# A change to a kernel

A Trainium2 kernel in Tile. Each change is traced through the code before it is run; then its result is given, and at the end why.

## The inputs

From the reference program:

~~~python
D_MODEL = 1024
BATCH = 1
SEQ = 512
DEPTH = 1
D_DN = 512
DN_HEADS = 4
DN_HEAD_DIM = 128
CONV_WIDTH = 4
CHUNK = 64
D_ATT = 512
ATT_HEADS = 8
ATT_HEAD_DIM = 64
DILATED_PATTERNS = ((128, 1), (512, 4), (2048, 16))
N_BUCKETS = 32
MAX_DISTANCE = 2048
D_MIX = D_DN + D_ATT
D_IN = 4 * D_DN + 2 * DN_HEADS + 4 * D_ATT
EPS = 1e-6
HEAD_DIM = 64
SWA_HEADS = 8
SWA_KV_HEADS = 2
SWA_GROUP = SWA_HEADS // SWA_KV_HEADS
WINDOW = 128
DIFF_HEADS = 4
DIFF_VDIM = 2 * HEAD_DIM
BLOCK = 128
D_FF = 2816
CONV_WIDTH_2 = 3
RMS_EPS = 1e-6
NEG_INF = -1e30
SWA_Q = SWA_HEADS * HEAD_DIM
SWA_KV = SWA_KV_HEADS * HEAD_DIM
DIFF_QK = DIFF_HEADS * 2 * HEAD_DIM
DIFF_V = DIFF_HEADS * DIFF_VDIM
IN_COLS = SWA_Q + 2 * SWA_KV + 2 * DIFF_QK + DIFF_V + 2 * D_MODEL
_drawn_inputs = setup_inputs
def setup_inputs(seed=0):
    out = dict(first_inputs(seed))
    for name, value in second_inputs(seed + 1).items():
        if name != "x":
            out[name + "_2"] = value
    return out
def setup_inputs(seed=0):
    import zlib
    import numpy as np
    out = dict(_drawn_inputs(seed))
    spreads = {}
    factors = {'q_norm_w': 8.0,
     'k_norm_w': 8.0,
     'norm1_g_2': 8.0,
     'swa_sinks_2': 159.012,
     'diff_lambda_2': 2.68,
     'diff_subln_g_2': 30.997,
     'norm2_g_2': 8.0,
     'conv_b_2': 24.741,
     'final_g_2': 22.953}
    for name, (base, spread) in spreads.items():
        noise = np.random.default_rng([zlib.crc32(name.encode()), seed]).standard_normal(out[name].shape)
        drawn = base * np.exp(spread * noise) if base else spread * noise
        out[name] = __import__('jax').numpy.asarray(drawn.astype(out[name].dtype))
    for name, factor in factors.items():
        out[name] = (out[name] * factor).astype(out[name].dtype)
    return out
~~~

## The kernel

This version passes the check below. Parts that the changes do not touch are left out, as marked.

~~~python
import math
from contextlib import ExitStack
import numpy as np
import concourse.bass as bass
import concourse.tile as tile
from concourse import mybir
from concourse._compat import with_exitstack
F32 = mybir.dt.float32
F32R = mybir.dt.float32r
I32 = mybir.dt.int32
AF = mybir.ActivationFunctionType
OP = mybir.AluOpType
AX = mybir.AxisListType
PSUM = bass.MemoryType.PSUM
DRAM = bass.MemoryType.DRAM
P = 128
T = 512
D = 1024
NB = T // P
KC = D // P
EPS = 1e-6
NEG = -1e30
FF = 2816
NJ = FF // P
WSLOT = 1024
PCOLS = {}
_off = 0
for _n, _w in (("norm_w", 8), ("conv", 48), ("dn_norm", 1), ("qn", 1), ("kn", 1), ("norm1", 8),
               ("subln", 1), ("norm2", 8), ("conv2", 66), ("convb2", 22), ("final", 8), ("b_ada", 48)):
    PCOLS[_n] = (_off, _w)
    _off += _w
NPCOL = _off
RCOLS = {"a_log": (0, 4), "dt": (4, 4), "sinks": (8, 8), "lam": (16, 256)}
NRCOL = 272
CCOLS = {"ident": (0, 128), "tri": (128, 128), "emask": (256, 128), "half": (384, 2), "quad": (386, 4)}
NCCOL = 390
@with_exitstack
def hybrid_kernel(ctx, tc, xT, pcols, rowp, cvec, consts, dmat, relT, onehot, wba, w1, wo1, wada, w2, wbr,
                  wo2, wup, wdn, out, dbg=None):
    nc = tc.nc
    dbg = dbg or {}
    cst = ctx.enter_context(tc.tile_pool(name="cst", bufs=1))
    sp = ctx.enter_context(tc.tile_pool(name="sp", bufs=1))
    wp = ctx.enter_context(tc.tile_pool(name="wp", bufs=1))
    gp = ctx.enter_context(tc.tile_pool(name="gp", bufs=1))
    pp = ctx.enter_context(tc.tile_pool(name="pp", bufs=1, space=PSUM))
    dp = ctx.enter_context(tc.tile_pool(name="dp", bufs=1, space=DRAM))
    NBIG = 39
    NFIL = 11
    NDN = 5
    uid = [0]
    def nm(s):
        uid[0] += 1
        return f"{s}_{uid[0]}"
    def big(name, dt=F32, n=T):
        return gp.tile([P, n], dt, name=nm(name), tag="big", bufs=NBIG)
    def fil(name, dt=F32, n=T):
        return gp.tile([P, n], dt, name=nm(name), tag="fil", bufs=NFIL)
    def small(name, n, bufs=12):
        return sp.tile([P, n], F32, name=nm(name), tag=f"s{n}", bufs=2 if n == 64 else bufs)
    def keep(name, n, dt=F32):
        return cst.tile([P, n], dt, name=name, tag=name, bufs=1)
    def ps_mm():
        return pp.tile([P, T], F32, name=nm("mm"), tag="mm", bufs=3)
    def ps_sc():
        return pp.tile([P, T], F32, name=nm("sc"), tag="sc", bufs=2)
    def ps_tp():
        return pp.tile([P, T], F32, name=nm("tp"), tag="tp", bufs=2)
    def ps_sm():
        return pp.tile([P, T], F32, name=nm("sm"), tag="sm", bufs=1)
    def show(name, ap):
        if name in dbg:
            nc.sync.dma_start(dbg[name], ap)
    mm = nc.tensor.matmul
    V, S, G = nc.vector, nc.scalar, nc.gpsimd
    pc = keep("pc", NPCOL)
    nc.sync.dma_start(pc, pcols)
    cc = keep("cc", NCCOL)
    rw = keep("rw", NRCOL)
    wb = big("wb", n=KC * 32)
    dm = keep("dm", 768)
    rel = cst.tile([33, 8], F32, name="rel")
    ohs = [gp.tile([33, 320], F32, name=nm("oh"), tag="big", bufs=NBIG) for _ in range(2)]
    cv = keep("cv", D)
    ones = keep("ones", P)
    V.memset(ones, 1.0)
    ind = keep("ind", 32)
    V.memset(ind, 0.0)
    V.memset(ind[0:64, 0:1], 1.0)
    V.memset(ind[64:128, 1:2], 1.0)
    def pcol(name, i=0):
        o = PCOLS[name][0] + i
        return pc[:, o:o + 1]
    def pcs(name):
        o, w = PCOLS[name]
        return pc[:, o:o + w]
    def rws(name):
        o, w = RCOLS[name]
        return rw[:, o:o + w]
    def ccs(name):
        o, w = CCOLS[name]
        return cc[:, o:o + w]
    ident = ccs("ident")
    def transpose(o, i):
        nc.tensor.transpose(o, i, ident)
    class Stream:
        def __init__(self):
            self.src = []
            self.done = {}
            self.made = 0
        def add(self, ap, n):
            self.src.append((ap, n))
            return len(self.src) - 1
        def make(self, i, pieces=1):
            ap, n = self.src[i]
            raw = wp.tile([P, WSLOT], F32, name=nm("wr"), tag="wr", bufs=4)
            cuts = [slice(a, a + n // pieces) for a in range(0, n, n // pieces)]
            for sl in cuts:
                nc.sync.dma_start(raw[:, sl], ap[:, sl])
                if pieces > 1:
                    yield
            hi = wp.tile([P, WSLOT], F32R, name=nm("wh"), tag="wh", bufs=5)
            lo = wp.tile([P, WSLOT], F32R, name=nm("wl"), tag="wl", bufs=5)
            self.done[i] = (hi, lo)
            for sl in cuts:
                S.copy(hi[:, sl], raw[:, sl])
                (G if 3 < i < 12 else V).tensor_tensor(lo[:, sl], raw[:, sl], hi[:, sl].bitcast(F32), OP.subtract)
                if pieces > 1:
                    yield
        def get(self, i, ahead=2):
            while self.made < len(self.src) and self.made <= i + ahead:
                for _ in self.make(self.made):
                    pass
                self.made += 1
            return self.done.pop(i)
    ws = Stream()
    i_w1 = [ws.add(w1[i], 1024) for i in range(32)]
    i_wo1 = [ws.add(wo1[i], 1024) for i in range(8)]
    i_w2 = [ws.add(w2[i], 1024) for i in range(14)]
    i_wg, i_wbr = [], []
    for c in range(4):
        i_w2.append(ws.add(w2[14 + c], 1024))
        i_wg += [ws.add(w2[18 + 2 * c + i], 1024) for i in range(2)]
    for m in range(8):
        while len(i_wg) < min(16, 2 * m + 10):
            i_wg.append(ws.add(w2[18 + len(i_wg)], 1024))
        i_wbr.append(ws.add(wbr[m], 1024))
    i_wo2 = [ws.add(wo2[i], 1024) for i in range(8)]
    HALF = NJ // 2
    i_up, i_dn = [], []
    for half in range(2):
        i_up.append([ws.add(wup[half * 2 * HALF + i], 1024) for i in range(2 * HALF)])
        lst = []
        for m in range(KC):
            b = half * HALF * P
            lst.append((ws.add(wdn[m, :, b:b + 6 * P], 6 * P), ws.add(wdn[m, :, b + 6 * P:b + 11 * P], 5 * P)))
        i_dn.append(lst)
    def mm3(ps, hi, lo, xh, xl, start, stop):
        mm(ps, hi, xh, start=start, stop=False)
        mm(ps, hi, xl, start=False, stop=False)
        mm(ps, lo, xh, start=False, stop=stop)
    def proj(ps, wl, acts, n=KC, first=True, last=True, tok=slice(0, T)):
        hi, lo = wl
        for k in range(n):
            mm3(ps[:, tok], hi[:, k * P:(k + 1) * P], lo[:, k * P:(k + 1) * P], acts[k][0][:, tok],
                acts[k][1][:, tok], first and k == 0, last and k == n - 1)
    def split(src, hi, lo, eng=None):
        S.copy(hi, src)
        (eng or V).tensor_tensor(lo, src, hi.bitcast(F32), OP.subtract)
    def newpair(name):
        return big(name + "h", F32R), big(name + "l", F32R)
    def actpair():
        return big("acth", F32R), fil("actl", F32R)
    def rsqrt(dst, src, n):
        t = small("rt", n)
        V.tensor_scalar(dst.bitcast(I32), src.bitcast(I32), -0.5, 1597463007.0, OP.mult, OP.add)
        for _ in range(3):
            V.scalar_tensor_tensor(t, dst, -0.5, dst, OP.mult, OP.mult)
            V.tensor_tensor(t, t, src, OP.mult)
            V.scalar_tensor_tensor(dst, t, 1.5, dst, OP.add, OP.mult)
    def rsqrt_act(dst, src, n):
        t = small("rt", n)
        S.activation(t, src, AF.Sqrt)
        V.reciprocal(dst, t)
        V.scalar_tensor_tensor(t, dst, -0.5, dst, OP.mult, OP.mult)
        V.tensor_tensor(t, t, src, OP.mult)
        V.scalar_tensor_tensor(dst, t, 1.5, dst, OP.add, OP.mult)
    def colsum(sqs, lhs=None, tok=slice(0, T)):
        lhs = ones[:, 0:32] if lhs is None else lhs
        n = len(sqs)
        ps = ps_sm()
        rounds = (n + 3) // 4
        for i, s in enumerate(sqs):
            r, j = divmod(i, 4)
            mm(ps[32 * j:32 * j + 32, tok], lhs, s[:, tok], start=(r == 0), stop=(r == rounds - 1),
               skip_group_check=True)
        sb = big("cs")
        w = 32 * min(n, 4)
        S.copy(sb[0:w, tok], ps[0:w, tok])
        tp = ps_tp()
        for t in range(tok.start // P, tok.stop // P):
            nc.tensor.transpose(tp[:, t * P:t * P + w], sb[0:w, t * P:(t + 1) * P], ident[0:w, 0:w])
        return tp.rearrange("p (t j z) -> p t j z", t=NB, j=4)
    def rowbc(ps, cols, blocks=range(NB)):
        for t in blocks:
            c = cols(t)
            transpose(ps[:, t * P:(t + 1) * P], c.to_broadcast([P, P]) if c.shape[1] == 1 else c)
    xa, x, sqs = [], [], []
    def split_x(c):
        hi, lo = newpair(f"xw{c}")
        S.activation(hi, x[c], AF.Copy, scale=pcol("norm_w", c))
        V.scalar_tensor_tensor(lo, x[c], pcol("norm_w", c), hi.bitcast(F32), OP.mult, OP.subtract)
        xa.append((hi, lo))
        sq = big("sq")
        G.tensor_tensor(sq, x[c], x[c], OP.mult)
        sqs.append(sq)
    first = ws.make(0, 4)
    for c in range(KC):
        if c % 2 == 0:
            next(first)
        t = fil(f"x{c}")
        nc.sync.dma_start(t, xT[:, c, :])
        x.append(t)
    nc.sync.dma_start(cc, consts)
    nc.sync.dma_start(rw, rowp.to_broadcast([P, NRCOL]))
    for c in range(KC):
        if c % 2 == 0:
            next(first)
        split_x(c)
        if c == 3:
            for _ in ws.make(1):
                pass
    for _ in ws.make(2):
        pass
    ws.made = 3
    nc.sync.dma_start(wb, wba)
    nc.sync.dma_start(rel, relT)
    for i in range(2):
        nc.sync.dma_start(ohs[i], onehot[:, i * 320:(i + 1) * 320])
    nc.sync.dma_start(cv, cvec.to_broadcast([P, D]))
    nc.sync.dma_start(dm, dmat)
    tp = colsum(sqs)
    ssum = small("ssum", 4)
    V.tensor_reduce(ssum, tp[:, :, :, 0], AX.X, OP.add)
    ms = small("ms", 4)
    V.tensor_scalar(ms, ssum, 1.0 / D, EPS, OP.mult, OP.add)
    rstd = keep("rstd", 4)
    rsqrt(rstd, ms, 4)
    ps = ps_tp()
    rowbc(ps, lambda t: rstd[:, t:t + 1])
    RST = big("RST")
    V.tensor_copy(RST, ps)
    for c in range(KC):
        V.tensor_scalar(wb[:, c * 32:c * 32 + 8], wb[:, c * 32:c * 32 + 8], pcol("norm_w", c), None, OP.mult)
    ps = ps_sm()
    for c in range(KC):
        j = c % 4
        mm(ps[32 * j:32 * j + 32, :], wb[:, c * 32:(c + 1) * 32], x[c], start=(c < 4), stop=(c >= 4),
# ... lines 259 to 269 left out
    def hb(ap):
        return ap.unsqueeze(2).to_broadcast([P, 4, 4])
    def v44(ap):
        return ap.rearrange("p (h t) -> p h t", h=4)
# ... lines 274 to 302 left out
    ps = ps_sm()
# ... lines 304 to 320 left out
    ct = wp.tile([P, WSLOT], F32, name="ct", tag="wr", bufs=4)
# ... lines 322 to 329 left out
    def adaln(n):
        for i in range(mod_made[0], min(48, mod_made[0] + n)):
            wa = wp.tile([P, WSLOT], F32, name=nm("wa"), tag="wr", bufs=4)
            nc.sync.dma_start(wa, wada[i])
            V.scalar_tensor_tensor(wa, wa, 0.5, cv, OP.mult, OP.mult, accum_out=mod[:, i:i + 1])
            mod_made[0] += 1
            part, last = divmod(i, 8)
            if last == 7:
                sl = slice(8 * part, 8 * part + 8)
                V.tensor_tensor(mod[:, sl], mod[:, sl], pcs("b_ada")[:, sl], OP.add)
                if part == 1:
                    V.scalar_tensor_tensor(a1, scale1, 1.0, pcs("norm1"), OP.add, OP.mult)
                elif part == 2:
                    V.tensor_scalar(hg1, gate1, 0.5, None, OP.mult)
                elif part == 4:
                    V.scalar_tensor_tensor(a2, scale2, 1.0, pcs("norm2"), OP.add, OP.mult)
    scr = dp.tile([8, P, 640], F32, name="scr")
    rows = dp.tile([8, 640], F32, name="rows")
    for i in range(2):
        ps = ps_sm()
        mm(ps[0:8, 0:320], rel, ohs[i], start=True, stop=True)
        fb = gp.tile([8, 320], F32, name=nm("fb"), tag="big", bufs=NBIG)
        V.tensor_copy(fb, ps[0:8, 0:320])
        nc.sync.dma_start(rows[:, i * 320:(i + 1) * 320], fb)
    nc.sync.dma_start(scr.rearrange("h p n -> p h n"), rows.unsqueeze(0).to_broadcast([P, 8, 640]))
    def dn_block(i, ch):
        ps = ps_mm()
        proj(ps, ws.get(i), xa)
        up = gp.tile([P, T + 4], F32, name=nm("up"), tag="up", bufs=2)
        V.memset(up[:, 0:4], 0.0)
        V.tensor_tensor(up[:, 4:4 + T], ps, RST, OP.mult)
        o = PCOLS["conv"][0]
        y = big("y")
        t = big("t")
        def tap(k):
            return up[:, 1 + k:1 + k + T], pc[:, o + k * 12 + ch:o + k * 12 + ch + 1]
        a3, w3 = tap(3)
        S.activation(y, a3, AF.Copy, scale=w3)
        a0, w0 = tap(0)
        S.activation(t, a0, AF.Copy, scale=w0)
        for k in (2, 1):
            ak, wk = tap(k)
            V.scalar_tensor_tensor(y, ak, wk, y, OP.mult, OP.add)
        V.tensor_tensor(y, y, t, OP.add)
        S.activation(t, y, AF.Tanh, scale=0.5)
        V.scalar_tensor_tensor(y, t, 1.0, y, OP.add, OP.mult)
        return y
    def proj_tok(idx, acts, scale, name):
        wl = [ws.get(i, ahead=0) for i in idx]
        res = []
        for t in range(NB):
            ps = ps_mm()
            for k in range(KC):
                hi, lo = wl[k // 2]
                o = (k % 2) * T
                sl = slice(t * P, (t + 1) * P)
                mm(ps, acts[k][0][:, sl], hi[:, o:o + T], start=(k == 0), stop=False)
                mm(ps, acts[k][0][:, sl], lo[:, o:o + T], start=False, stop=False)
                mm(ps, acts[k][1][:, sl], hi[:, o:o + T], start=False, stop=(k == KC - 1))
            o = fil(name)
            if scale is None:
                S.copy(o, ps)
            else:
                S.activation(o, ps, AF.Copy, scale=scale[:, t:t + 1])
            res.append(o)
        return res
    def softmax_block(pr, ps, n, bias, init, Z, M):
        V.tensor_tensor_reduce(pr, ps[:, :n], bias, -1.0, init, OP.add, OP.min, M)
        S.activation(pr, pr, AF.Exp, bias=M, scale=-1.0, accum_out=Z)
    def tri_tiles(name):
        a, b, c = big(name), big(name), big(name, n=256)
        return [b[:, 384:512], c, b[:, 0:384], a]
    QD = nc.sync
    DILP = False
    def halves(t):
        return [t[0:64], t[64:128]]
    def q_pack(hi, lo):
        res = []
        for h in range(2):
            a = big("qp", F32R)
            QD.dma_start(a[0:64].bitcast(F32), halves(hi)[h].bitcast(F32))
            QD.dma_start(a[64:128].bitcast(F32), halves(lo)[h].bitcast(F32))
            res.append((a, halves(hi)[h]))
        return res
    def k_pack(hi, lo):
        res = []
        for h in range(2):
            a = big("kp", F32R)
            for half in halves(a):
                QD.dma_start(half.bitcast(F32), halves(hi)[h].bitcast(F32))
            res.append((a, halves(lo)[h]))
        return res
    def score(ps, q, qs, k, ks):
        n = ks.stop - ks.start
        if q[1] is None:
            mm(ps[:, 0:n], q[0][:, qs], k[0][:, ks], start=True, stop=True)
            return
        mm(ps[:, 0:n], q[0][:, qs], k[0][:, ks], start=True, stop=False)
        mm(ps[:, 0:n], q[1][:, qs], k[1][:, ks], start=False, stop=True)
    def causal_probs(q, k, bias, Z, M):
        pr = tri_tiles("pr")
        for t in reversed(range(NB)):
            n = (t + 1) * P
            ps = ps_sc()
            score(ps, q, blk[t], k, slice(0, max(n, 256)))
            softmax_block(pr[t], ps, n, bias[:, 384 - t * P:384 - t * P + n], 1e38, Z[:, t:t + 1], M[:, t:t + 1])
        return pr
    def causal_transpose(pr):
        pT = tri_tiles("pT")[::-1]
        for kb in range(NB):
            tp = ps_tp()
            for t in range(kb, NB):
                transpose(tp[:, (t - kb) * P:(t - kb + 1) * P], pr[t][:, kb * P:(kb + 1) * P])
            S.copy(pT[kb], tp[:, :(NB - kb) * P])
        return pT
    def scale_probs(pr, Z):
        rz = small("rz", 4)
        V.reciprocal(rz, Z)
        for t in range(NB):
            V.tensor_scalar(pr[t], pr[t], rz[:, t:t + 1], None, OP.mult)
    blk = [slice(c * P, (c + 1) * P) for c in range(4)]
    PITCH = P * P + P
    def c4(ap):
        return ap.rearrange("p (c i) -> p c i", c=4)
    def v24(ap):
        return ap.rearrange("p (h t) -> p h t", h=2)
    def dnt(name, n=T):
        return gp.tile([P, n], F32, name=nm(name), tag="dnt", bufs=NDN)
    def small_t(name, bufs):
        return gp.tile([P, P], F32, name=nm(name), tag=name, bufs=bufs)
    def one(name, n):
        return gp.tile([P, n], F32, name=nm(name), tag=name, bufs=1)
    def new_Yb():
        Yb = one("Yb", 256)[0:64]
        G.memset(Yb, 0.0)
        G.memset(Yb[:, 0:256:17], 1.0)
        return Yb
    dnw = keep("dnw", 1)
    V.tensor_scalar(dnw, pcol("dn_norm"), 0.5, None, OP.mult)
    DQ = nc.sync
    class Group:
        def __init__(self, g):
            self.g = g
            self.yk, self.yq, self.vs, self.E, self.eg, self.U = [], [], [], [], [], []
            self.St = [None] * 2
            self.uscr = dp.tile([8, PITCH], F32, name=f"uscr{g}")
            self.iscr = dp.tile([8, 8, 16, 32], F32, name=f"iscr{g}")
            self.sl = slice(8 * g, 8 * g + 8)
            if g == 0:
                self.Yb = new_Yb()
            self.P1z = P1z
        def col(self, t, h, c):
            return t[:, 8 * self.g + 4 * h + c:8 * self.g + 4 * h + c + 1]
        def keep8(self, name):
            return keep(f"{name}{self.g}", 8)
        def project(self, what, h, idx):
            ch = {"q": 0, "k": 4, "v": 8}[what] + 2 * self.g + h
            y = dn_block(idx, ch)
            if what == "v":
                pt = ps_tp()
                for c in range(4):
                    transpose(pt[:, blk[c]], y[:, blk[c]])
                vt = big("vs")
                for c in range(4):
                    S.activation(vt[:, blk[c]], pt[:, blk[c]], AF.Copy, scale=self.hnk[:, 4 * h + c:4 * h + c + 1])
                self.vs.append(vt)
            else:
                (self.yk if what == "k" else self.yq).append(y)
        def stats(self):
            sq = []
# ... lines 500 to 516 left out
        def decay(self, h):
            pG = ps_tp()
            rowbc(pG, lambda t: self.col(gc, h, t))
            eg = dnt("eg")
            S.activation(eg, pG, AF.Exp)
            E = big("E")
            for c in range(4):
                V.scalar_tensor_tensor(E[:, blk[c]], pG[:, blk[c]], self.col(negc, h, c), ccs("emask"), OP.add, OP.add)
            S.activation(E, E, AF.Exp)
            self.eg.append(eg)
            self.E.append(E)
        def inner(self, h):
# ... lines 529 to 532 left out
            U = big("U")
# ... lines 534 to 543 left out
        def base(self):
            N = one("bn", 256)[0:64]
# ... lines 546 to 550 left out
            def sub(t, r0, c0, s, n):
                return bass.AP(t.tensor, t.offset + r0 * 16 + c0, [list(t.ap[0]), [34 * s, n], [16, s], [1, s]])
            for s in (2, 4, 8):
# ... lines 554 to 556 left out
                W = one("bw", 64)[0:64, 0:n * s * s].rearrange("p (q a k) -> p q a k", q=n, a=s)
                def prod(a, b):
                    for q in range(n):
                        V.tensor_tensor(tmp[:, q], a[:, q].unsqueeze(2).to_broadcast(sh),
                                        b[:, q].rearrange("p b k -> p k b").unsqueeze(1).to_broadcast(sh), OP.mult)
# ... lines 562 to 565 left out
            YX = one("btmp", T)[0:64].rearrange("p (j w i) -> p j w i", j=16, w=2)
# ... lines 567 to 570 left out
            DX = one("bn", 256)
# ... lines 572 to 575 left out
        def quads(self):
            for c in range(8):
                for r in range(4):
                    rows = slice(32 * r, 32 * r + 32)
                    yield c, c // 4, slice((c % 4) * P + 32 * r, (c % 4) * P + 32 * r + 32), rows
        def level0(self):
            YX = one("YX", T)
# ... lines 583 to 585 left out
            YX = YX.rearrange("p (c w j) -> p c w j", c=8, w=2)
# ... lines 587 to 603 left out
        def level1(self):
            YX = self.YX
# ... lines 606 to 609 left out
            X = one("X64", T)[0:64]
# ... lines 611 to 632 left out
            X = X.rearrange("p (c j) -> p c j", c=8)
            S.activation(X[32:64, :, 0:32], p2v[32:64], AF.Copy, scale=-1.0)
            Y = Yd.rearrange("p (c j) -> p c j", c=8)
# ... lines 636 to 640 left out
        def level2(self):
            X, Y = self.X, self.Yd
# ... lines 643 to 655 left out
        def level(self, s):
            (self.level0, self.level1, self.level2)[s]()
        def scan(self, c):
# ... lines 659 to 666 left out
            for h in range(2):
                St = self.St[h]
                R = self.vs[h][:, blk[c]]
# ... lines 670 to 677 left out
            for h in range(2):
                St = self.St[h]
                if c < 3:
# ... lines 681 to 683 left out
                    if c:
                        V.scalar_tensor_tensor(Sn, St, self.col(egl, h, c), pn[:, 0:P], OP.mult, OP.add)
                    else:
                        V.tensor_copy(Sn, pn[:, 0:P])
                po = ps_sm()
# ... lines 689 to 694 left out
        def norm(self):
# ... lines 696 to 710 left out
            for h in range(2):
                pr = ps_tp()
                rowbc(pr, lambda t: ro[:, 4 * h + t:4 * h + t + 1])
                V.scalar_tensor_tensor(self.vs[h], self.vs[h], dnw, pr, OP.mult, OP.mult)
    P1z = one("P1z", 256).rearrange("p (c i) -> p c i", c=8)
# ... lines 716 to 718 left out
    def pj(g, what, h):
        g.project(what, h, next(nxt))
# ... lines 721 to 757 left out
    def qk_pair():
        raws, sq = [], []
        for _ in range(2):
            ps = ps_mm()
            proj(ps, ws.get(next(nxt)), xa)
            r = fil("qr")
            V.tensor_copy(r, ps)
            t = fil("sqf")
            S.activation(t, ps, AF.Square)
            raws.append(r)
# ... lines 768 to 777 left out
        for c in range(2):
            rx = fil("rx")
            S.copy(rx.rearrange("p (t z e) -> p t z e", t=NB, z=2),
                   r3[:, :, 2 * c:2 * c + 2].unsqueeze(3).to_broadcast([P, NB, 2, 64]))
            pr = ps_tp()
            rowbc(pr, lambda t: rx[:, t * P:(t + 1) * P])
            V.scalar_tensor_tensor(raws[c], raws[c], qw8 if c else pcol("kn"), pr, OP.mult, OP.mult)
            if DILP:
                pair = fil("qkh", F32R), fil("qkl", F32R)
                split(raws[c], *pair)
                raws[c] = (q_pack if c else k_pack)(*pair)
            else:
                raws[c] = [(h, None) for h in halves(raws[c])]
        return raws
    def gate2():
        ps = ps_mm()
        proj(ps, ws.get(next(nxt)), xa)
        u = fil("gu")
        V.tensor_tensor(u, ps, RST, OP.mult)
        t = fil("gt")
        S.activation(t, u, AF.Tanh, scale=0.5)
        V.scalar_tensor_tensor(u, t, 1.0, u, OP.add, OP.mult)
        return u
    mixa, mixd = [], []
    def dil_scores(c, k, q):
        prs = []
        for hh in range(2):
# ... lines 805 to 807 left out
            Z = small("Z", 4)
            M = small("M", 4)
# ... lines 810 to 814 left out
    def dil_out(c, prs):
        pT = [causal_transpose(prs[hh]) for hh in range(2)]
        po = ps_sm()
        for kb in range(NB):
            for hh in range(2):
                h = 2 * c + hh
                mm(po[64 * hh:64 * hh + 64, kb * P:T], va[kb][:, h * 64:(h + 1) * 64], pT[hh][kb],
                   start=(kb == 0), stop=(kb == NB - 1), skip_group_check=True)
        y = big("yat")
        S.activation(y, po, AF.Copy, scale=0.5)
        return y
    def gate_dn(h):
        g = (g0, g1)[h // 2]
        o = g.vs[h % 2]
        g2 = gate2()
        G.tensor_tensor(o, o, g2, OP.mult)
        pair = newpair("mixd")
        split(o, *pair)
        mixd.append(pair)
    def gate_att(y):
        g2 = gate2()
        G.tensor_tensor(y, y, g2, OP.mult)
        pair = newpair("mixa")
        split(y, *pair)
        mixa.append(pair)
    k, q = qk_pair()
    prs = dil_scores(0, k, q)
# ... lines 842 to 860 left out
    g1.scan(2)
    g1.scan(3)
    k, q = qk_pair()
    y = dil_out(2, prs)
    prs = dil_scores(3, k, q)
    adaln(4)
    g1.norm()
    gate_dn(2)
    gate_att(y)
    gate_dn(3)
    y = dil_out(3, prs)
    adaln(4)
    gate_att(y)
    mix = mixd + mixa
    HA, HB, FULL = slice(0, 256), slice(256, 512), slice(0, 512)
    def square(dst, src):
        S.activation(dst, src, AF.Square)
    def norm_rows(sq, tok, root):
        tp = colsum(sq, tok=tok)
        t0, t1 = tok.start // P, tok.stop // P
        ssum = small("ssum", 4)
        V.tensor_reduce(ssum[:, t0:t1], tp[:, t0:t1, :, 0], AX.X, OP.add)
        V.tensor_scalar(ssum[:, t0:t1], ssum[:, t0:t1], 1.0 / D, EPS, OP.mult, OP.add)
        r = small("rn", 4)
        root(r[:, t0:t1], ssum[:, t0:t1], t1 - t0)
        ps = ps_tp()
        rowbc(ps, lambda t: r[:, t:t + 1], range(t0, t1))
        return ps
    def modnorm(a, b, res):
        def go(xs, ps, c, tok):
            t = big("hn")
            V.scalar_tensor_tensor(t[:, tok], xs[c][:, tok], a[:, c:c + 1], ps[:, tok], OP.mult, OP.mult)
            while len(res) <= c:
                res.append(newpair("h"))
            hi, lo = res[c]
            S.activation(hi[:, tok], t[:, tok], AF.Identity, bias=b[:, c:c + 1])
            V.scalar_tensor_tensor(lo[:, tok], t[:, tok], b[:, c:c + 1], hi[:, tok].bitcast(F32), OP.add, OP.subtract)
        return go
    def residual(n, tail, matmuls, evac, load, norm, root=rsqrt):
        xs, sq = [None] * n, [None] * n
        held = {}
        def block(m, tok):
            pm = ps_mm()
            matmuls(pm, m, tok, held)
            evac(xs[m][:, tok], pm[:, tok], m)
            square(sq[m][:, tok], xs[m][:, tok])
        def start(m):
            xs[m] = load(m)
            sq[m] = big("sq")
        for m in range(n - tail):
            start(m)
            block(m, FULL)
        ps = None
        for i, tok in enumerate((HA, HB)):
            for j, m in enumerate(range(n - tail, n)):
                if i == 0:
                    start(m)
                block(m, tok)
                if i:
                    for c in range(j * n // tail, (j + 1) * n // tail):
                        norm(xs, ps, c, HA)
            ps = norm_rows(sq, tok, root)
        for c in range(n):
            norm(xs, ps, c, HB)
        return xs
    def load_x(m):
        t = big("x1")
        nc.sync.dma_start(t, xT[:, m, :])
        return t
    def simple_matmuls(idx, acts):
        def go(ps, m, tok, held):
            if m not in held:
                held[m] = ws.get(idx[m])
            proj(ps, held[m], acts, tok=tok)
        return go
    ha = []
    x1 = residual(KC, 5, simple_matmuls(i_wo1, mix), lambda x, ps, m: V.tensor_tensor(x, x, ps, OP.add), load_x,
                  modnorm(a1, shift1, ha))
    show("x1", x1[0])
    xscr = dp.tile([KC, P, T], F32, name="xscr")
    for m in range(KC):
        nc.sync.dma_start(xscr[m], x1[m])
    lamt = small("lamt", 64)
    lsum = small("lsum", 2)
    lv = rws("lam").rearrange("p (a d) -> p a d", a=4)
    for i in range(2):
        V.scalar_tensor_tensor(lamt, lv[:, 2 * i], 1.0, lv[:, 2 * i + 1], OP.mult, OP.mult,
                               accum_out=lsum[:, i:i + 1])
    S.activation(lsum, lsum, AF.Exp)
    lam_init = 0.8 - 0.6 * math.exp(0.0)
    nlam = keep("nlam", 1)
    V.tensor_tensor(nlam, lsum[:, 1:2], lsum[:, 0:1], OP.subtract)
    V.tensor_scalar(nlam, nlam, -lam_init, None, OP.add)
    def plain_split(idx, scale=1.0):
        ps = ps_mm()
        proj(ps, ws.get(idx), ha)
        hi, lo = fil("ph", F32R), fil("pl", F32R)
        S.activation(hi, ps, AF.Copy, scale=scale)
        V.scalar_tensor_tensor(lo, ps, scale, hi.bitcast(F32), OP.mult, OP.subtract)
        return hi, lo
    def plain(idx, name, scale=None):
        ps = ps_mm()
        proj(ps, ws.get(idx), ha)
        o = fil(name)
        if scale is None:
            S.copy(o, ps)
        else:
            S.activation(o, ps, AF.Copy, scale=scale)
        return o
    show("ha0", ha[0][0].bitcast(F32))
    vd = proj_tok(i_w2[0:4], ha, None, "vd")
    od, sqd = [], []
    def diff_scores(h, q, k):
        bias = big("bd")
        G.tensor_scalar(bias, dm[:, 0:512], -(2.0 ** (-2.0 * (h + 1))), None, OP.mult)
        prs, Zs = [], []
        for m in range(2):
            Z = small("Z", 4)
            M = small("M", 4)
            hs = slice(64 * m, 64 * m + 64)
            prs.append(causal_probs(q[m], k[m], bias, Z, M))
            rz = small("rz", 4)
            V.reciprocal(rz, Z)
            Zs.append(rz)
        c1 = small("c1", 4)
        V.tensor_scalar(c1, Zs[1], nlam, None, OP.mult)
        for t in range(NB):
            V.tensor_scalar(prs[1][t], prs[1][t], c1[:, t:t + 1], None, OP.mult)
            V.scalar_tensor_tensor(prs[0][t], prs[0][t], Zs[0][:, t:t + 1], prs[1][t], OP.mult, OP.add)
        return prs[0]
    def diff_out(h, pr):
        pt = causal_transpose(pr)
        po = ps_sm()
        for kb in range(NB):
            mm(po[:, kb * P:T], vd[kb][:, h * P:(h + 1) * P], pt[kb],
               start=(kb == 0), stop=(kb == NB - 1), skip_group_check=True)
        o = big("od")
        V.tensor_copy(o, po)
        s = big("sq")
        S.activation(s, po, AF.Square)
        od.append(o)
        sqd.append(s)
    pend = None
    for h in range(4):
        kdh = k_pack(*plain_split(i_w2[4 + 2 * h]))
        qdh = q_pack(*plain_split(i_w2[5 + 2 * h], 0.125))
        adaln(2)
        if pend is not None:
            diff_out(h - 1, pend)
        pend = diff_scores(h, qdh, kdh)
    ka = k_pack(*plain_split(i_w2[12]))
    vaf = plain(i_w2[13], "vaf")
    adaln(2)
# ... lines 1014 to 1020 left out
    def diff_norm():
# ... lines 1022 to 1028 left out
        for h in range(4):
            pr = ps_tp()
            rowbc(pr, lambda t: rd[:, 4 * h + t:4 * h + t + 1])
            V.scalar_tensor_tensor(od[h], od[h], sg, pr, OP.mult, OP.mult)
            pair = newpair("odp")
            split(od[h], *pair)
            dpair.append(pair)
    nsink = keep("nsink", 8)
    V.tensor_scalar(nsink, rws("sinks"), -1.0, None, OP.mult)
    apair = []
    def swa_probs(c, hh, q):
        h = c + 4 * hh
        hs = slice(64 * hh, 64 * hh + 64)
        bias = sp.tile([P, 256], F32, name=nm("bs"), tag="bs", bufs=2)
        G.tensor_scalar(bias, dm[:, 512:768], -(2.0 ** (-1.0 * (h + 1))), None, OP.mult)
        prs = [big("pr") for _ in range(2)]
        pr = [prs[t // 2][:, (t % 2) * 256:(t % 2) * 256 + (256 if t else 128)] for t in range(NB)]
        Z = small("Z", 4)
        M = small("M", 4)
        for t in range(NB):
            n = 256 if t else 128
            k0 = max(t - 1, 0) * P
            ps = ps_sc()
# ... lines 1052 to 1057 left out
        V.reciprocal(rz, Z)
        for t in range(NB):
            V.tensor_scalar(pr[t], pr[t], rz[:, t:t + 1], None, OP.mult)
        return pr
    def swa_out(hh, pr, po):
        pt = []
        for i in range(2):
            tp = ps_tp()
            for kb in (2 * i, 2 * i + 1):
                o = (kb % 2) * 256
                transpose(tp[:, o:o + P], pr[kb][:, P:2 * P] if kb else pr[kb])
                if kb < NB - 1:
                    transpose(tp[:, o + P:o + 2 * P], pr[kb + 1][:, 0:P])
            n = 512 if i == 0 else 384
            pe = big("pT")
            S.copy(pe[:, :n], tp[:, :n])
            pt += [pe[:, 0:256], pe[:, 256:512]]
        for t in range(NB):
            o = po[64 * hh:64 * hh + 64, blk[t]]
            if t:
                mm(o, vat[:, (t - 1) * P + 64 * hh:(t - 1) * P + 64 * hh + 64], pt[t - 1][:, P:2 * P],
                   start=True, stop=False, skip_group_check=True)
            mm(o, vat[:, t * P + 64 * hh:t * P + 64 * hh + 64], pt[t][:, 0:P],
               start=(t == 0), stop=True, skip_group_check=True)
    tg = []
    def gate_block():
        ps = ps_mm()
        proj(ps, ws.get(i_wg[len(tg)]), ha)
        t = fil("tg")
        S.activation(t, ps, AF.Tanh, scale=0.5)
        tg.append(t)
        adaln(1)
    def swa_pair(c, prs):
        po = ps_sm()
        for hh in range(2):
            swa_out(hh, prs[hh], po)
        o = big("oa")
        V.tensor_copy(o, po)
        pair = newpair("oap")
        split(o, *pair)
        apair.append(pair)
    pend = None
    for c in range(4):
        q = q_pack(*plain_split(i_w2[14 + c], 0.125))
        adaln(1)
        prs = [swa_probs(c, hh, q) for hh in range(2)]
        if pend is not None:
            swa_pair(c - 1, pend)
        pend = prs
        if c == 0:
            diff_norm()
        gate_block()
        gate_block()
    swa_pair(3, pend)
    adaln(2)
    mg = []
    for m in range(KC):
        while len(tg) < min(16, 2 * m + 10):
            gate_block()
        hi, lo = ws.get(i_wbr[m])
        pa = ps_mm()
        proj(pa, (hi[:, 0:T], lo[:, 0:T]), apair, n=4)
        pd = ps_mm()
        proj(pd, (hi[:, T:2 * T], lo[:, T:2 * T]), dpair, n=4)
        ta, td = tg[2 * m], tg[2 * m + 1]
        V.scalar_tensor_tensor(ta, ta, 1.0, pa, OP.add, OP.mult)
        V.scalar_tensor_tensor(td, td, 1.0, pd, OP.add, OP.mult)
        G.tensor_tensor(ta, ta, td, OP.add)
        hi, lo = newpair("mg")
        split(ta, hi, lo)
        mg.append((hi, lo))
    def load_x1(m):
        t = big("x2")
        nc.sync.dma_start(t, xscr[m])
        return t
    hb2 = []
    x1 = residual(KC, 5, simple_matmuls(i_wo2, mg),
                  lambda x, ps, m: V.scalar_tensor_tensor(x, ps, hg1[:, m:m + 1], x, OP.mult, OP.add), load_x1,
                  modnorm(a2, shift2, hb2))
    show("x2", x1[0])
    c2o = PCOLS["conv2"][0]
    def up_proj(js):
        w = [(ws.get(i_up[0][2 * j]), ws.get(i_up[0][2 * j + 1])) for j in js]
        p = [(f(), f()) for f in (ps_mm, ps_sc)[:len(js)]]
        for tok in (HA, HB):
            for pp_, ww in zip(p, w):
                for a, b in zip(pp_, ww):
                    proj(a, b, hb2, tok=tok)
        return p
    def gated(j, done=None):
        half, jj = divmod(j, HALF)
        if done is None:
            ps, pg = ps_mm(), ps_mm()
            proj(ps, ws.get(i_up[half][2 * jj]), hb2)
            proj(pg, ws.get(i_up[half][2 * jj + 1]), hb2)
        else:
            ps, pg = done
        up = gp.tile([P, T + 4], F32, name=nm("up"), tag="up", bufs=2)
        V.memset(up[:, 0:4], 0.0)
        S.copy(up[:, 4:4 + T], ps)
        y = big("ya")
        V.tensor_scalar(y, up[:, 4:4 + T], pc[:, c2o + 44 + j:c2o + 45 + j], None, OP.mult)
        for tap in (1, 0):
            V.scalar_tensor_tensor(y, up[:, 2 + tap:2 + tap + T],
                                   pc[:, c2o + tap * 22 + j:c2o + tap * 22 + j + 1], y, OP.mult, OP.add)
        S.activation(y, y, AF.Gelu, bias=pcol("convb2", j))
        V.tensor_tensor(y, y, pg, OP.mult)
        pair = actpair()
        split(y, *pair)
        return pair
    def down_matmuls(half, act):
        def go(ps, m, tok, held):
            if m not in held:
                held[m] = [ws.get(i) for i in i_dn[half][m]]
            a, b = held[m]
            proj(ps, a, act[0:6], n=6, last=False, tok=tok)
            proj(ps, b, act[6:11], n=5, first=False, tok=tok)
        return go
    def add_down(x, ps, m):
        V.scalar_tensor_tensor(x, ps, gate2c[:, m:m + 1], x, OP.mult, OP.add)
    act = [gated(j, p) for j, p in enumerate(up_proj((0, 1)))]
    act += [gated(j) for j in range(2, HALF)]
    down = down_matmuls(0, act)
    for m in range(KC):
        ps = ps_mm()
        down(ps, m, FULL, {})
        add_down(x1[m], ps, m)
    act = [gated(HALF + j) for j in range(HALF)]
    S.activation(small("rt", 2), ones[:, 0:2], AF.Sqrt)
    res = []
    def norm3(xs, ps, c, tok):
        w = tok.stop - tok.start
        if c % 2 == 0:
            res[:] = [big("res", n=2 * w).rearrange("p (c t) -> p c t", c=2)]
        V.scalar_tensor_tensor(res[0][:, c % 2], xs[c][:, tok], pcs("final")[:, c:c + 1], ps[:, tok],
                               OP.mult, OP.mult)
        if c % 2:
            nc.sync.dma_start(out[(c - 1) * P:(c + 1) * P, tok].rearrange("(c p) t -> p c t", c=2), res[0])
    residual(KC, 2, down_matmuls(1, act), add_down, lambda m: x1[m], norm3, rsqrt_act)
def _t5_bucket(dist):
    n_buckets, max_distance = 32, 2048
    max_exact = n_buckets // 2
    d = np.maximum(dist, 1).astype(np.float64)
    large = max_exact + (np.log(d / max_exact) / math.log(max_distance / max_exact)
                         * (n_buckets - max_exact)).astype(np.int32)
    large = np.minimum(large, n_buckets - 1)
    return np.where(dist < max_exact, dist, large).astype(np.int32)
def _constants():
    p = np.arange(P)
    cc = np.zeros((P, NCCOL), np.float32)
    cc[:, 0:128] = np.eye(P)
    cc[:, 128:256] = p[:, None] <= p[None, :]
    cc[:, 256:384] = np.where(p[None, :] >= p[:, None], 0.0, NEG)
    cc[:, 384:386] = (p[:, None] // 16) % 2 == np.arange(2)[None, :]
    cc[:, 386:390] = (p[:, None] // 32) == np.arange(4)[None, :]
    dmat = np.zeros((P, 768), np.float32)
    dl = p[:, None] - np.arange(512)[None, :] + 384
    dmat[:, 0:512] = np.where(dl >= 0, dl, 1e33)
    dl = p[:, None] + 128 - np.arange(256)[None, :]
    dmat[:, 512:768] = np.where((dl >= 0) & (dl < 128), dl, 1e33)
    y = np.arange(640)
    d = 511 - y
    m = np.zeros(640)
    m += (d >= 0) & (d <= 128)
    m += (d >= 0) & (d <= 512) & (d % 4 == 0)
    m += (d >= 0) & (d % 16 == 0)
    oh = np.zeros((33, 640), np.float32)
    oh[_t5_bucket(np.maximum(d, 0)), y] = 1.0
    oh[32] = np.where(m > 0, np.log(np.maximum(m, 1)), NEG)
    return cc, dmat, oh
def _blocks(w):
    k, n = w.shape
    return w.reshape(k // P, P, n // P, P).transpose(2, 1, 0, 3).reshape(n // P, P, k)
def _wide(w):
    return w.reshape(4, 2, P, T).transpose(0, 2, 1, 3).reshape(4, P, 2 * T)
def _cols(v):
    return v.reshape(-1, P).T
def _layout(inp):
    a = {k: np.asarray(v) for k, v in inp.items()}
    cat = np.concatenate
    w = a["w_in"][0]
    r = {}
    r["xT"] = a["x"][0].T.reshape(KC, P, T).transpose(1, 0, 2)
    dup = lambda v: cat([v, v]).reshape(P, 1)
    r["pcols"] = cat([
        _cols(a["norm_w"][0]), _cols(a["conv_w"][0].reshape(-1)), a["dn_norm_w"][0].reshape(P, 1),
# ... lines 1244 to 1249 left out
    r["relT"] = cat([a["rel_bias"].T, np.ones((1, 8), np.float32)])
    wba = np.zeros((P, KC, 32), np.float32)
    wba[:, :, 0:8] = w[:, 2048:2056].reshape(KC, P, 8).transpose(1, 0, 2)
    r["wba"] = wba.reshape(P, KC * 32)
    seg = {n: _blocks(w[:, o:o + 512]) for n, o in
           (("q", 0), ("k", 512), ("v", 1024), ("z", 1536), ("aq", 2056), ("ak", 2568), ("g", 3592))}
# ... lines 1256 to 1275 left out
_INS = ["xT", "pcols", "rowp", "cvec", "consts", "dmat", "relT", "onehot", "wba", "w1", "wo1", "wada", "w2", "wbr",
        "wo2", "wup", "wdn"]
def kernel(**inputs):
# ... lines 1279 to 1283 left out
    for name in _INS:
        a = np.ascontiguousarray(lay[name])
        arrays[f"in_{name}_dram"] = a
        args.append(nc.dram_tensor(f"in_{name}_dram", a.shape, mybir.dt.from_np(a.dtype), kind="ExternalInput").ap())
    args.append(nc.dram_tensor("out_0_dram", (D, T), F32, kind="ExternalOutput").ap())
    with tile.TileContext(nc) as tc:
        hybrid_kernel(tc, *args)
    r = _run(nc, [arrays], core_ids=[0])
    return np.ascontiguousarray(r.results[0]["out_0_dram"].T)[None]
~~~

## The check

Each version is built for the chip and then run in the instruction-level simulator with its race detector on. The run must end, and the outputs must be finite and agree with the reference within bounds. A version can fail by a data race, a semaphore race, a deadlock, NaN or inf, wrong values, a read of memory that it has not written, or a refusal by the build. The simulator fills memory that was never written with NaN and refuses most reads of bytes that still belong to an earlier tile. Tile gives a tile its slot at its first write; tiles of one tag take their slots in the order in which the code first writes them, while other ready work may be reordered; a deadlock over slots is found when the kernel is built.

## Change 1, to the kernel above

~~~diff
--- before.py
+++ after.py
@@ -45,9 +45,10 @@
     gp = ctx.enter_context(tc.tile_pool(name="gp", bufs=1))
     pp = ctx.enter_context(tc.tile_pool(name="pp", bufs=1, space=PSUM))
     dp = ctx.enter_context(tc.tile_pool(name="dp", bufs=1, space=DRAM))
-    NBIG = 39
+    NBIG = 31
     NFIL = 11
     NDN = 5
+    NQK = 8
     uid = [0]
     def nm(s):
         uid[0] += 1
@@ -56,6 +57,8 @@
         return gp.tile([P, n], dt, name=nm(name), tag="big", bufs=NBIG)
     def fil(name, dt=F32, n=T):
         return gp.tile([P, n], dt, name=nm(name), tag="fil", bufs=NFIL)
+    def qkt(name):
+        return gp.tile([P, T], F32R, name=nm(name), tag="qk", bufs=NQK)
     def small(name, n, bufs=12):
         return sp.tile([P, n], F32, name=nm(name), tag=f"s{n}", bufs=2 if n == 64 else bufs)
     def keep(name, n, dt=F32):
@@ -169,8 +172,8 @@
         (eng or V).tensor_tensor(lo, src, hi.bitcast(F32), OP.subtract)
     def newpair(name):
         return big(name + "h", F32R), big(name + "l", F32R)
-    def actpair():
-        return big("acth", F32R), fil("actl", F32R)
+    def actpair(jj):
+        return qkt("acth") if jj < NQK else big("acth", F32R), fil("actl", F32R)
     def rsqrt(dst, src, n):
         t = small("rt", n)
         V.tensor_scalar(dst.bitcast(I32), src.bitcast(I32), -0.5, 1597463007.0, OP.mult, OP.add)
@@ -406,7 +409,7 @@
     def q_pack(hi, lo):
         res = []
         for h in range(2):
-            a = big("qp", F32R)
+            a = qkt("qp")
             QD.dma_start(a[0:64].bitcast(F32), halves(hi)[h].bitcast(F32))
             QD.dma_start(a[64:128].bitcast(F32), halves(lo)[h].bitcast(F32))
             res.append((a, halves(hi)[h]))
@@ -414,7 +417,7 @@
     def k_pack(hi, lo):
         res = []
         for h in range(2):
-            a = big("kp", F32R)
+            a = qkt("kp")
             for half in halves(a):
                 QD.dma_start(half.bitcast(F32), halves(hi)[h].bitcast(F32))
             res.append((a, halves(lo)[h]))
@@ -1162,7 +1165,7 @@
                                    pc[:, c2o + tap * 22 + j:c2o + tap * 22 + j + 1], y, OP.mult, OP.add)
         S.activation(y, y, AF.Gelu, bias=pcol("convb2", j))
         V.tensor_tensor(y, y, pg, OP.mult)
-        pair = actpair()
+        pair = actpair(jj)
         split(y, *pair)
         return pair
     def down_matmuls(half, act):
~~~

### Trace

1. Hunks in order.
 - `NBIG` 39 → 31 and new `NQK = 8`: tag "big" loses eight slots of [128,512] fp32.
 - New `qkt`: F32R [P,T] tiles under tag "qk", 8 slots.
 - `actpair(jj)`: high half from "qk" when jj < 8, else from "big"; low half still "fil".
 - `q_pack`, `k_pack`: the packed tile moves from "big" to "qk".
 - `gated`: passes `jj`.
 No matmul, DMA, shape or PSUM bank changes.

2. Space. A slot is 512 × 4 = 2048 bytes per partition. Before: 39 × 2048 = 79872. After: (31 + 8) × 2048 = 79872. Growth is 0, so no space question remains.

3. Does the new return expression parse as intended? `return qkt("acth") if jj < NQK else big("acth", F32R), fil("actl", F32R)` gives a 2-tuple whose first member is the conditional. `split(y, *pair)` gets hi and lo, both F32R as before, and `jj` comes from `divmod(j, HALF)` above the call. Closed.

4. Who writes the new tiles before they are read? For `qp`, two DMAs fill partitions 0:64 and 64:128. For `kp`, the loop over `halves(a)` fills both. For `acth`, `S.copy(hi, src)` fills all 512 columns. The bitcasts and the engines are unchanged. Nothing unwritten is read.

5. Can "qk" run short in the diff and window phases? Head 0 takes kp 2 and qp 2; head 1 takes four more while head 0's scores may still run: 8. Head 2 waits for head 0's `score` matmuls, which need nothing from head 2. Then `ka` keeps 2 through the window loop and each `q_pack` takes 2, with releases as scores end. Slots come from a free pool, so the long-lived `ka` does not stand in the way of q for c = 3. Closed.

6. "qk" in the feed-forward part. Half 0 takes 8 for jj = 0..7 and "big" for jj = 8, 9, 10. Half 1, jj = 0, waits until the `down` matmuls of half 0, m = 7, have read `act`; those come earlier and need no half 1 tile. "big" there holds x1 8, hb2 16, acth 3 = 27, plus up to four `ya`. Closed.

7. `DILP = False`, so `qk_pair` takes `raws[c] = [(h, None) ...]` and packs nothing. Through the delta-net and dilated phases the eight "qk" slots stand idle, and "big" has lost eight with no user moved out. Do 31 suffice there?

8. Start of the kernel: xa pairs 16, sq 8, wb 1, ohs 2 = 27, cs 28, RST 29. It fits, and the squares are released by `colsum`.

9. Count at `k, q = qk_pair()` after `g1.scan(3)`, with `prs` holding the scores for c = 2:
 - xa: 16, read later by every `gate2` through `proj(ps, ws.get(...), xa)`.
 - RST: 1, read by `V.tensor_tensor(u, ps, RST, OP.mult)`.
 - `mixd` entries 0 and 1: the printed tail calls only `gate_dn(2)` and `gate_dn(3)`, and `mix = mixd + mixa` must hold 8 pairs for `KC`, so two pairs are already made: 4 tiles.
 - `mixa` entries 0 and 1: only the y of `dil_out(2)` and `dil_out(3)` is gated in the tail, so two pairs exist: 4 tiles.
 - `g1.vs`: 2, read by `g1.norm()` and `gate_dn`.
 - `prs` for c = 2: `tri_tiles` takes 3 "big" per head, two heads: 6. The body of `dil_scores` is partly left out, but `dil_out` reads `prs[hh]` through `causal_transpose`, whose four-part layout is that of `causal_probs`.
 Sum: 16 + 1 + 4 + 4 + 2 + 6 = 33. The pool has 31; before, it had 39. Bias tiles, and g1's yk, yq and E during the scans, would only add to this.

10. Could something be released early by reordering? The probabilities of c = 2 go only through the transposes of `dil_out(2)`, whose copies fill `pT` tiles. Those are "big" tiles first written after all 33, so the tag order holds them back; only two "tp" banks exist, so the transposes cannot run on without the copies. The xa tiles go only after the last `gate2`. Its fil tiles `gu`, `gt` are first written after the `rx` tiles of the last `qk_pair`. Those need row statistics; the lines that form them are partly left out, but the collected `sq` list and the form of `r3` point to `colsum`, which writes a "big" `cs` behind the blocked tile. The mix pairs go only in `residual`, and `vs` only after `norm`. The ring closes: the next "big" tile waits for a slot whose release needs work behind that same tile.

11. Second place, printed in full: `residual(KC, 5, simple_matmuls(i_wo1, mix), ...)`. Live: mix 16, xs 8, sq 8 = 32 against 31 when `square` first writes `sq[7]` for HA. Is this one closed too? Mix is released by the HB matmuls, which write "mm" banks and xs and do not need `sq[7]`, so a scheduler that moves them ahead may escape. If it keeps code order, `norm_rows(sq, HA)` blocks before them. The second residual, with mg 16, has the same sum. Possible, not certain.

12. Races and values: dependencies are tracked per tile and the arithmetic is unchanged, so no race or wrong value follows from the diff. The operand at most risk is a slot that never frees, not one read too soon.

13. Weighing. The new tag holds wherever it is used, but the cut of "big" also covers the dilated phase, which gains nothing and needs at least 33 slots. That shortage is met first and has no visible way out; the 32-slot residual backs it. The forecast is a cycle over slots found when the kernel is built. The remaining doubt lies in the unprinted scheduling lines and in how far the scheduler reorders.

Verdict before the run: it deadlocks (chance of passing: 8 in 100).

### Result

The version deadlocked.

~~~text
DeadlockException: Deadlock detected!
Tile bs_1116_5120 (needed by I-5121, InstTensorScalarPtr from kernel.py::1046) is waiting for a slot of tag 'bs' of pool 'sp' (bufs=2); all of that tag's slots are held by bs_1056_4866, bs_1067_4901.
Tile up_1505_7219 (needed by I-7220, InstMemset from kernel.py::1159) is waiting for a slot of tag 'up' of pool 'gp' (bufs=2); all of that tag's slots are held by up_205_1208, up_233_1321.
Tile y_206_1211 (needed by I-1213, InstActivation from kernel.py::370) is waiting for a slot of tag 'big' of pool 'gp' (bufs=31); all of that tag's slots are held by E_109_555, E_115_586, E_197_1153, RST_52_224, U_199_1164, vs_127_658, vs_145_753, xw0h_15_115, xw0l_16_116, xw1h_18_121, xw1l_19_122, xw2h_21_129, xw2l_22_130, xw3h_24_135, xw3l_25_136, xw4h_30_149, xw4l_31_150, xw5h_33_155, xw5l_34_156, xw6h_36_163, xw6l_37_164, xw7h_39_169, xw7l_40_170, y_151_792, y_158_835, y_168_980, y_181_1075, y_75_369, y_82_412, y_89_455, y_96_498.
Tile sc_219_1268 (needed by I-1269, InstMatmult from kernel.py::678) is waiting for a slot of tag 'sc' of pool 'pp' (bufs=2); all of that tag's slots are held by sc_213_1243, sc_215_1254.
Tile mm_441_2264 (needed by I-2271, InstMatmult from kernel.py::162) is waiting for a slot of tag 'mm' of pool 'pp' (bufs=3); all of that tag's slots are held by mm_365_1942, mm_371_1977, mm_433_2223.
Tile wh_546_2631 (needed by I-2633, InstTensorCopy from kernel.py::129) is waiting for a slot of tag 'wh' of pool 'wp' (bufs=5); all of that tag's slots are held by wh_373_1980, wh_435_2226, wh_443_2267, wh_454_2329, wh_460_2364.
Tile wa_643_2992 (needed by I-2993, InstDMACopy from kernel.py::336) is waiting for a slot of tag 'wr' of pool 'wp' (bufs=4); all of that tag's slots are held by wr_545_2629, wr_553_2670, wr_584_2770, wr_590_2805.
If the tiles on a line above must be live at the same time, raise bufs= for their tag or give some of them another tag.
  line 1292, in kernel: with tile.TileContext(nc) as tc:
~~~

## Trying a fix

Step 7 found it: "big" loses eight slots with no user moved out. The message meets it before step 9's point: y_206 finds 31 held, namely xw 16, y 8, E 3, vs 2, RST 1, U 1. `NBIG = 31` set it off; 39 is needed without extra space.

~~~diff
--- before.py
+++ after.py
@@ -46,8 +46,8 @@
     pp = ctx.enter_context(tc.tile_pool(name="pp", bufs=1, space=PSUM))
     dp = ctx.enter_context(tc.tile_pool(name="dp", bufs=1, space=DRAM))
-    NBIG = 31
+    NBIG = 39
     NFIL = 11
     NDN = 5
-    NQK = 8
+    NQK = NDN
     uid = [0]
     def nm(s):
@@ -458,5 +458,5 @@
         return ap.rearrange("p (h t) -> p h t", h=2)
     def dnt(name, n=T):
-        return gp.tile([P, n], F32, name=nm(name), tag="dnt", bufs=NDN)
+        return gp.tile([P, n], F32, name=nm(name), tag="qk", bufs=NQK)
     def small_t(name, bufs):
         return gp.tile([P, P], F32, name=nm(name), tag=name, bufs=bufs)
~~~

"big" regains 39 slots while packs and five `acth` stay outside it. "qk" takes over the five "dnt" slots, so space returns to the original total. In code order the delta-net tiles end first; a diff head needs 4, the window loop 2 for `ka` plus 2 for q, each feed-forward half 5. Gates, `ha`, `apair`, `dpair` and `mg`, up to 38 "big" tiles, fit again. The risk is an unprinted use of "dnt" beyond that phase. Chance of passing: 91 in 100.

The patched version passed the check.

The run confirms that 39 "big" slots with five in "qk" suffice; it was not run on a chip. "39 is needed" is not shown: no count between 31 and 39 was tried. The gates `tg` are "fil" tiles and hold no "big" slot; the 38 are `ha`, `apair`, `dpair` and three `mg` pairs. The patch cures the shortage and keeps "qk", but gives up three of its eight slots: two heads' packs cannot be held together, and only `acth` with `jj < 5` leave "big". Reading `dnt` as confined to the delta-net phase rests partly on left-out lines.

## Why change 1 failed

The rule, from the check's text: tiles of one tag get their slots in the order in which the code first writes them, and a cycle over slots stops the build. A tile that finds no free slot therefore holds back every later tile of its tag, even those whose work would release one.

Before the change the 39 slots of "big" served every phase, so the slots that the packed tiles used in the attention phases were free for the delta-net phase, which packs nothing. Without `offset=`, a separate tag of equal total size cannot lend its idle slots back. In the patch `NBIG = 39` gives that phase its "big" slots back, and letting the `dnt` tiles share "qk" pays for the space.

On a chip. The build stops while the instructions are being ordered, so no program exists and nothing reaches a chip.

The trace in hindsight. Step 7 holds and names the deciding loss: eight "big" slots go in phases that pack nothing. Step 9 counts that loss at a later point than the one where the build stopped.

Step 13 is false where it says "That shortage is met first". The first "big" tile refused is y_206 in `dn_block`, and no `mixd`, `mixa` or `prs` tile is among the 31 holders, so step 9's 33 tiles at the last `qk_pair` are never reached. Step 9's sum is right, but rests partly on left-out lines; step 10's `cs` link is a guess from `r3`.

The result settles that reordering does not rescue 31 slots in the delta-net phase. Step 11's 32 tiles in `residual` were not tested at 31. The trace also left "big" uncounted at the `mg` loop, where `ha` 16, `apair` 8, `dpair` 8 and three `mg` pairs make 38 in code order. The patched version has 39 slots for both places.

To carry over. When slots are moved from a shared tag to a new one, count the live tiles of the old tag in every phase where fewer moved tiles are live than slots were moved, starting with the earliest (here the delta-net projections, where none are), since those phases lose more slots than they are relieved of.
